# A change to a kernel

A Trainium2 kernel in Tile. Each change is traced through the code before it is run; then its result is given, and at the end why.

## The inputs

From the reference program:

~~~python
D_MODEL = 1024
BATCH = 1
SEQ = 256
DEPTH = 2
N_A_LAYERS = DEPTH // 2
N_B_LAYERS = DEPTH - N_A_LAYERS
RMS_EPS = 1e-6
RET_HEADS = D_MODEL // 256
RET_QK_DIM = D_MODEL // RET_HEADS
RET_V_DIM = 2 * D_MODEL // RET_HEADS
RET_IN_WIDTH = 6 * D_MODEL
RET_CHUNK = 128
RET_ROT_BASE = 10000.0
GN_EPS = 1e-6
ATT_HEADS = 16
ATT_HEAD_DIM = D_MODEL // ATT_HEADS
DIL_GROUPS = ((128, 1), (512, 4), (2048, 16))
N_GROUPS = 3
ATT_BLOCK = 128
ROPE_THETA = 500000.0
ROPE_DIMS = ATT_HEAD_DIM // 4
Q_WIDTH = N_GROUPS * ATT_HEADS * ATT_HEAD_DIM
D_FF = 2816
CONV_WIDTH = 3
MEM_LEN = 256
EPS = 1e-6
GLA_HEADS = 4
GLA_DV = 96
GLA_DK = 48
GLA_QK = GLA_HEADS * GLA_DK
GLA_WIDTH = GLA_HEADS * GLA_DV
GLA_GATE_RANK = 16
GLA_TAU = 16.0
GLA_CHUNK = 64
CONV_WIDTH_2 = 256
CONV_K = 3
MLA_HEADS = 6
MLA_NOPE = 64
MLA_ROPE = 32
MLA_V = 64
MLA_Q_RANK = 256
MLA_KV_RANK = 256
MLA_WIDTH = MLA_HEADS * MLA_V
ROPE_BASE = 10000.0
Q_BLOCK = 128
D_MIX = GLA_WIDTH + CONV_WIDTH_2 + MLA_WIDTH
def setup_inputs(seed=0):
    out = dict(first_inputs(seed))
    for name, value in second_inputs(seed + 1).items():
        if name != "x":
            out[name + "_2"] = value
    return out
def setup_inputs(seed=0):
    import zlib
    import numpy as np
    out = dict(_drawn_inputs(seed))
    spreads = {}
    factors = {'kv_norm': 3.264,
     'norm_ffn_post': 2.89,
     'ffn_conv_b': 2.833,
     'norm_mix_2': 4.492,
     'gla_b_gate_2': 44.078,
     'gla_norm_2': 64.0,
     'mla_q_norm_2': 8.0,
     'mla_kv_norm_2': 8.0,
     'norm_xattn_2': 29.041,
     'norm_mem_2': 27.652,
     'norm_final_2': 7.945}
    for name, (base, spread) in spreads.items():
        noise = np.random.default_rng([zlib.crc32(name.encode()), seed]).standard_normal(out[name].shape)
        drawn = base * np.exp(spread * noise) if base else spread * noise
        out[name] = __import__('jax').numpy.asarray(drawn.astype(out[name].dtype))
    for name, factor in factors.items():
        out[name] = (out[name] * factor).astype(out[name].dtype)
    return out
~~~

## The kernel

This version passes the check below. Parts that the changes do not touch are left out, as marked.

~~~python
from contextlib import ExitStack
import numpy as np
import concourse.bass as bass
import concourse.tile as tile
from concourse import mybir
from concourse._compat import with_exitstack
F32 = mybir.dt.float32
F32R = mybir.dt.float32r
BF16 = mybir.dt.bfloat16
I32 = mybir.dt.int32
AF = mybir.ActivationFunctionType
ALU = mybir.AluOpType
PSUM = bass.MemoryType.PSUM
T = 256
D = 1024
DFF = 2816
NFF = DFF // 128
EPS = 1e-6
NEG = -1.0e30
LNEXP = "natural_log_exp_and_others"
GAINS = {}
_off = 0
# ... lines 23 to 31 left out
NGAIN = _off
def _bc(ap, shape):
    return ap.to_broadcast(shape)
@with_exitstack
def tile_hybrid_decoder(ctx: ExitStack, tc: tile.TileContext, I, out, stages=None):
    nc = tc.nc
    act, dve, pool, pe = nc.scalar, nc.vector, nc.gpsimd, nc.tensor
    cst = ctx.enter_context(tc.tile_pool(name="cst", bufs=1))
    wraw = ctx.enter_context(tc.tile_pool(name="wraw", bufs=3))
    wsp = ctx.enter_context(tc.tile_pool(name="wsp", bufs=5))
    wk = ctx.enter_context(tc.tile_pool(name="wk", bufs=5))
    sm = ctx.enter_context(tc.tile_pool(name="sm", bufs=8))
    acc = ctx.enter_context(tc.tile_pool(name="acc", bufs=4, space=PSUM))
    def stage_pool(stack, name, bufs=1, **kw):
        return stack.enter_context(tc.tile_pool(name=name, bufs=bufs, reuse_waits="tile", **kw))
    class Banks:
        def __init__(self, pl, tags):
            self.pl, self.tags = pl, tags
        def tile(self, shape, dt, tag, name):
            tg, n = self.tags[tag]
            return self.pl.tile(shape, dt, tag=tg, name=name, bufs=n)
    x = [cst.tile([128, D], F32, name=f"x{t}") for t in range(2)]
    ident = cst.tile([128, 128], F32, name="ident")
    gains = cst.tile([128, NGAIN], F32, name="gains")
    nc.sync.dma_start(out=ident, in_=I["c_ident"])
    for t in range(2):
        nc.sync.dma_start(out=x[t], in_=I["x"][t * 128:(t + 1) * 128, :])
    act.dma_start(out=gains, in_=I["gains"])
    mhalf = cst.tile([128, 8], F32, name="mhalf")
    pool.memset(mhalf, -0.5)
    ones = cst.tile([128, 1], F32, name="ones")
    pool.memset(ones, 1.0)
    def gain(name, j):
        o, w = GAINS[name]
        return gains[:, o + j:o + j + 1]
    def wload(pieces, nk, nc_cols, g=None, g0=0):
        raw = wraw.tile([128, 2048], F32, tag="raw", name="raw")
# ... lines 69 to 76 left out
        for k0 in range(0, nk, per):
            n = min(per, nk - k0)
            h = wsp.tile([128, 1024], F32R, tag="h", name="wh")
            l = wsp.tile([128, 1024], F32R, tag="l", name="wl")
# ... lines 81 to 97 left out
    def mm3(ps, xh, xl, wh, wl, first, last, a_form):
        for i, (u, w) in enumerate(((xh, wh), (xl, wh), (xh, wl))):
            lt, r = (u, w) if a_form else (w, u)
            pe.matmul(ps, lhsT=lt, rhs=r, start=first and i == 0, stop=last and i == 2)
    def proj_a(xT, pieces, nk, ncols, g=None, g0=0, split=512, skew=False, finish=None, par=False):
        xh, xl = xT
        ng = ncols // split
        ps = [[acc.tile([128, 512], F32, tag="acc", name="pa") for _ in range(ng)] for _ in range(2)]
        kstep = min(nk, 2048 // ncols) if ncols in (256, 576, 768) else 4
        loaded = []
        for k0 in range(0, nk, kstep):
            n = min(kstep, nk - k0)
            w = wload([p[k0 * 128:(k0 + n) * 128, :] for p in pieces], n, ncols, g, g0 + k0)
            loaded.append((k0, n, w))
        if skew:
            order = [(t, li, k) for t in range(2) for li in range(len(loaded)) for k in range(loaded[li][1])]
        else:
            order = [(t, li, k) for li in range(len(loaded)) for k in range(loaded[li][1]) for t in range(2)]
        for t, li, k in order:
            k0, n, (hs, ls) = loaded[li]
            kk = k0 + k
            ts = slice(t, T, 2) if par else slice(t * 128, (t + 1) * 128)
            for c in range(ng):
                cs = slice(c * split, (c + 1) * split)
                mm3(ps[t][c][:, :split], xh[:, kk, ts], xl[:, kk, ts], hs[k][:, cs], ls[k][:, cs],
                    kk == 0, kk == nk - 1, True)
            if finish and kk == nk - 1:
                finish(t, ps[t])
        return ps
    def proj_b(xT, pieces, nk, ncols, g=None, g0=0):
        xh, xl = xT
        nj = ncols // 128
        ps = [acc.tile([128, 2, 256], F32, tag="acc", name="pb") for _ in range((nj + 1) // 2)]
# ... lines 131 to 139 left out
    def proj_out(zT, src, nk, g, finish):
        zh, zl = zT
        ps = [[acc.tile([128, 512], F32, tag="acc", name="po") for _ in range(2)] for _ in range(2)]
        def mms(t, k0, n, w):
            for c in range(2):
                hs, ls = w[c]
                for k in range(n):
                    kk = k0 + k
                    ts = slice(t * 128, (t + 1) * 128)
                    mm3(ps[t][c], zh[:, kk, ts], zl[:, kk, ts], hs[k], ls[k], kk == 0, kk == nk - 1, True)
        for k0 in range(0, nk, 4):
            w = [wload([src[k0 * 128:(k0 + 4) * 128, c * 512:(c + 1) * 512]], 4, 512, g, k0) for c in range(2)]
            if k0 + 4 < nk:
                for c in range(2):
                    hs, ls = w[c]
                    for k in range(4):
                        kk = k0 + k
                        for t in range(2):
                            ts = slice(t * 128, (t + 1) * 128)
                            mm3(ps[t][c], zh[:, kk, ts], zl[:, kk, ts], hs[k], ls[k], kk == 0, False, True)
            else:
                for t in range(2):
                    mms(t, k0, 4, w)
                    finish(t, ps[t])
    def rstd(ss, n):
        r = sm.tile([128, 8], F32, tag="rs", name="rs")
        pool.tensor_scalar(r[:, :n], ss, EPS, None, ALU.add)
        pool.tensor_tensor(out=r[:, :n], in0=r[:, :n], in1=mhalf[:, :n], op=ALU.pow)
        return r[:, :n]
    def split(hdst, ldst, src):
        act.copy(out=hdst, in_=src)
        dve.tensor_tensor(out=ldst, in0=src, in1=hdst.bitcast(F32), op=ALU.subtract)
    def stats(src):
        scr = wk.tile([128, D], BF16, tag="w", name="sq")
        ss = sm.tile([128, 1], F32, tag="ss", name="ss")
        act.activation(out=scr, in_=src, func=AF.Square, scale=1.0 / 32.0, accum_out=ss)
        return rstd(ss, 1)
    def transpose_in(src, t, pspool, tag, dst):
        dh, dl = dst
        ts = slice(t * 128, (t + 1) * 128)
        for j in range(2):
            ps = pspool.tile([128, 4, 128], F32, tag=tag, name="pt")
            for k in range(4):
                kk = 4 * j + k
                pe.transpose(ps[:, k, :], src[:, kk * 128:(kk + 1) * 128], ident)
            split(dh[:, 4 * j:4 * j + 4, ts], dl[:, 4 * j:4 * j + 4, ts], ps)
    def new_xT(name="xT"):
        return (cst.tile([128, 8, T], F32R, tag=name + "h", name=name + "h"),
                cst.tile([128, 8, T], F32R, tag=name + "l", name=name + "l"))
    def rows(rs, pspool, tag, dst):
        ps = pspool.tile([128, 512], F32, tag=tag, name="prow")
        for t in range(2):
            pe.matmul(ps[:, t * 128:(t + 1) * 128], lhsT=_bc(rs[t], [128, 128]), rhs=ident, start=True, stop=True)
        dve.tensor_copy(out=dst, in_=ps[:, :T])
        return dst
    def post_norm(t, ps, gpost):
        ss = sm.tile([128, 2], F32, tag="ss2", name="ss2")
        r = sm.tile([128, 1], F32, tag="ss", name="pr")
        ds = []
        for c in range(2):
            cs = slice(c * 512, (c + 1) * 512)
            scr = wk.tile([128, 512], BF16, tag="scr", name="scr", bufs=1)
            act.activation(out=scr, in_=ps[c], func=AF.Square, scale=1.0 / 32.0, accum_out=ss[:, c:c + 1])
            d = wk.tile([128, 512], F32, tag="w", name="dx")
# ... lines 204 to 214 left out
    def plain_add(t, ps):
        for c in range(2):
            cs = slice(c * 512, (c + 1) * 512)
            dve.tensor_tensor(out=x[t][:, cs], in0=x[t][:, cs], in1=ps[c], op=ALU.add)
    def load_row(pl, name, j):
        g = pl.tile([128, D], F32, name="grow")
        pool.dma_start(out=g, in_=I[name][j:j + 1, :].partition_broadcast(128)
                       if I[name].shape[0] > 1 else I[name].partition_broadcast(128))
        return g
    def silu_of(dst, src):
        log_sigmoid(dst, src)
        act.activation(out=dst, in_=dst, func=AF.Exp)
        dve.tensor_tensor(out=dst, in0=dst, in1=src, op=ALU.mult)
    def log_sigmoid(dst, src):
        act.activation(out=dst, in_=src, func=AF.Abs)
        act.activation(out=dst, in_=dst, func=AF.Exp, scale=-1.0)
        act.activation(out=dst, in_=dst, func=AF.Ln, bias=1.0)
        dve.scalar_tensor_tensor(out=dst, in0=src, scalar=0.0, in1=dst, op0=ALU.min, op1=ALU.subtract)
    def retention(before_out=None, after=()):
        st = ExitStack()
        zp = stage_pool(st, "rz", side="right")
        inner = ExitStack()
        p1 = stage_pool(inner, "r1")
        p2 = stage_pool(inner, "r2", bufs=2)
        ps = stage_pool(inner, "rps", bufs=4, space=PSUM)
        gpost = load_row(zp, "norm_mix_post", 0)
        cs = p1.tile([128, 2, T], F32, name="cs")
        nc.sync.dma_start(out=cs, in_=I["c_retcs"])
        dec = p1.tile([128, 4, 384], F32, name="dec")
        nc.sync.dma_start(out=dec, in_=I["c_dec"])
        zh = zp.tile([128, 16, T], F32R, name="zh")
        zl = zp.tile([128, 16, T], F32R, name="zl")
        xT = new_xT()
        rs = []
        for t in range(2):
            transpose_in(x[t], t, ps, "wk", xT)
            rs.append(stats(x[t]))
        rbc = rows(rs, ps, "wk", p1.tile([128, T], F32, name="rbc"))
        csr = p1.tile([128, 2, T], F32, name="csr")
        for i in range(2):
            dve.tensor_tensor(out=csr[:, i, :], in0=cs[:, i, :], in1=rbc, op=ALU.mult)
        win = I["ret_w_in"]
        dst = {}
        for h in range(4):
            if h % 2 == 0:
                for nm, base in (("q", 0), ("k", 1024)):
                    bk = proj_b(xT, [win[:, base + h * 256:base + h * 256 + 512]], 8, 512, "ret")
                    o = p1.tile([128, 4, T], F32, tag="qk" + nm, name="qk" + nm)
                    for i in range(2):
                        a = wk.tile([128, 2, T], F32, tag="w", name="ra")
                        b = wk.tile([128, 2, T], F32, tag="w", name="rb")
# ... lines 266 to 271 left out
                for i in range(2):
                    sp = ps.tile([128, 512], F32, tag="wk", name="sp")
# ... lines 274 to 280 left out
                    s = p2.tile([128, 384], F32, tag="st", name="st", bufs=3)
# ... lines 282 to 285 left out
            v = p2.tile([128, 2, 512], F32, tag="v", name="v")
            for t in range(2):
                act.activation(out=v[:, t, :], in_=va[t][0], func=AF.Copy, scale=rs[t])
            yn = p2.tile([128, 2, 512], F32, tag="yn", name="yn")
            for t in range(2):
                y = ps.tile([128, 512], F32, tag="wk", name="y")
# ... lines 292 to 296 left out
                bs = sm.tile([128, 6], F32, tag="bs", name="bs")
                mv = sm.tile([128, 2], F32, tag="mv", name="mv")
# ... lines 299 to 303 left out
            sg = p2.tile([128, 4, T], F32, tag="sg", name="sg")
# ... lines 305 to 308 left out
            for t in range(2):
                ts = slice(t * 128, (t + 1) * 128)
                yt = ps.tile([128, 4, 128], F32, tag="wk", name="yt")
                for f in range(4):
                    pe.transpose(yt[:, f, :], yn[:, t, f * 128:(f + 1) * 128], ident)
                z = wk.tile([128, 4, 128], F32, tag="w", name="z")
# ... lines 315 to 319 left out
        if use:
            use(after)
        st.close()
    def ffn(l):
        st = ExitStack()
        p1 = stage_pool(st, "f1")
        p2 = stage_pool(st, "f2", bufs=4)
        ps = stage_pool(st, "fps", bufs=4, space=PSUM)
        gpost = load_row(p1, "norm_ffn_post", l)
        xT = new_xT()
        rs = []
        for t in range(2):
            transpose_in(x[t], t, ps, "wk", xT)
            rs.append(stats(x[t]))
        rbc = rows(rs, ps, "wk", p1.tile([128, T], F32, name="rbc"))
        tc.keep_in_program_order(act.preload_act_table(AF.Gelu_apprx_tanh))
        dn = [[ps.tile([128, 512], F32, tag="wk", name="dn") for _ in range(2)] for _ in range(2)]
        up, down = I["ffn_w_up"][l], I["ffn_w_down"][l]
        cw, cb = f"cw{l}", f"cb{l}"
        def down_mms(group, finish=None):
            w = [wload([down[u * 256:(u + 1) * 256, :]], 2, 1024) for u, _, _ in group]
            for t in range(2):
                ts = slice(t * 128, (t + 1) * 128)
                for c in range(2):
                    c_ = slice(c * 512, (c + 1) * 512)
                    for (u, h, lo), (wh, wl) in zip(group, w):
                        for i in range(2):
                            mm3(dn[t][c], h[:, i, ts], lo[:, i, ts], wh[i][:, c_], wl[i][:, c_],
                                u == 0 and i == 0, u == 10 and i == 1, True)
                if finish:
                    finish(t)
        pend = []
        for u in range(11):
            bk = proj_b(xT, [up[:, u * 256:(u + 1) * 256], up[:, DFF + u * 256:DFF + (u + 1) * 256]], 8, 512,
                        f"ffn{l}")
            gp = p2.tile([128, 2, T + 2], F32, tag="gp", name="gp")
            dve.memset(gp[:, :, 0:2], 0.0)
            dve.tensor_tensor(out=gp[:, :, 2:], in0=bk[0], in1=_bc(rbc[:, None, :], [128, 2, T]), op=ALU.mult)
            cv = p2.tile([128, 2, T], F32, tag="cv", name="cv")
# ... lines 359 to 367 left out
            a = p2.tile([128, 2, T], F32, tag="a", name="a")
            dve.tensor_tensor(out=a, in0=bk[1], in1=cv, op=ALU.mult)
            ah = p2.tile([128, 2, T], F32R, tag="ah", name="ah")
            al = p2.tile([128, 2, T], F32R, tag="al", name="al")
# ... lines 372 to 378 left out
    def softmax_unit(sp, mask, scale, n0, p2, den, ng):
        s = p2.tile([128, 384], F32, tag="s", name="s")
        for t, (a, b) in enumerate(((0, 128), (128, 384))):
            dve.tensor_tensor_reduce(out=s[:, a:b], in0=sp[:, a:b], in1=mask[:, a:b], scale=-scale, scalar=3.0e38,
                                     op0=ALU.add, op1=ALU.min, accum_out=ng[t])
            act.activation(out=s[:, a:b], in_=s[:, a:b], func=AF.Exp, scale=-1.0, bias=ng[t], accum_out=den[t])
        return s
    def causal_heads(qT, kT, vv, mask, scale, p2, ps, nh, den, ng, finish):
        for h0 in range(0, nh, 4):
            n = min(4, nh - h0)
            o = ps.tile([128, 2, 4, 64], F32, tag="o", name="o")
            for h in range(h0, h0 + n):
                q, k = qT(h), kT(h)
                sp = ps.tile([128, 384], F32, tag="s", name="sp")
# ... lines 393 to 396 left out
                pt = ps.tile([128, 384], F32, tag="t", name="pT")
                for b in range(3):
                    pe.transpose(pt[:, b * 128:(b + 1) * 128], p[:, b * 128:(b + 1) * 128], ident)
                pT = p2.tile([128, 384], F32, tag="pT", name="pTs")
# ... lines 401 to 405 left out
    def rope(dst, nh, lo, half, C, S):
        a = sm.tile([128, 8, 2 * half], F32, tag=f"ropea{half}", name="ropea", bufs=2)[:, :nh, :]
        b = sm.tile([128, 8, 2 * half], F32, tag=f"ropeb{half}", name="ropeb", bufs=2)[:, :nh, :]
        d = dst[:, :, lo:lo + 2 * half]
        dve.tensor_tensor(out=a, in0=d, in1=_bc(C[:, None, :], [128, nh, 2 * half]), op=ALU.mult)
        dve.tensor_tensor(out=b[:, :, :half], in0=d[:, :, half:], in1=_bc(S[:, None, :half], [128, nh, half]),
                          op=ALU.mult)
        dve.tensor_tensor(out=b[:, :, half:], in0=d[:, :, :half], in1=_bc(S[:, None, half:], [128, nh, half]),
                          op=ALU.mult)
        dve.tensor_tensor(out=d, in0=a, in1=b, op=ALU.add)
    def dilated(before_out=None, after=()):
        st = ExitStack()
        zp = stage_pool(st, "az", side="right")
        inner = ExitStack()
        p1 = stage_pool(inner, "a1")
        p2 = stage_pool(inner, "a2", bufs=2)
        ps = Banks(stage_pool(inner, "aps", space=PSUM), {"s": ("s", 2), "t": ("t", 1), "o": ("o", 1), "wk": ("s", 2)})
        gpost = load_row(zp, "norm_mix_post", 1)
        m0 = p1.tile([128, 2, 256], F32, name="m0")
        nc.sync.dma_start(out=m0, in_=I["c_mask0"])
        m12 = p1.tile([128, 2, 128], F32, name="m12")
        nc.sync.dma_start(out=m12, in_=I["c_mask12"])
        rt = p1.tile([128, 2, 2, 16], F32, name="rt")
        nc.sync.dma_start(out=rt, in_=I["c_rope"])
        tc.keep_in_program_order(act.preload_act_table_set(LNEXP))
        zh = zp.tile([128, 8, T], F32R, name="zh")
        zl = zp.tile([128, 8, T], F32R, name="zl")
        xT = new_xT()
        rn = []
        for t in range(2):
            transpose_in(x[t], t, ps, "wk", xT)
            rn.append(stats(x[t]))
        rbc = rows(rn, ps, "wk", p1.tile([128, T], F32, name="rbc"))
        rp = p1.tile([128, 2], F32, name="rp")
        pt = ps.tile([128, 2, 128], F32, tag="t", name="prp")
        for r in range(2):
            pe.transpose(pt[:, r, :], rbc.rearrange("p (i r) -> p r i", r=2)[:, r, :], ident)
        dve.tensor_copy(out=rp, in_=pt[:, :, 0])
        rs = [rp[:, r:r + 1] for r in range(2)]
        wkv, wq = I["att_w_kv"], I["att_w_q"]
        def unit(pieces, g, ncols, finish):
            proj_a(xT, pieces, 8, ncols, g, split=ncols, par=True, skew=False, finish=finish)
        def heads_T(nh, dst):
            def fin(r, ps_, lo=0):
                d = wk.tile([128, 8, 64], F32, tag="w", name="kq")[:, :nh, :]
                act.activation(out=d, in_=ps_[0][:, lo:lo + nh * 64].rearrange("p (h d) -> p h d", h=nh),
                               func=AF.Copy, scale=rs[r])
                rope(d, nh, 0, 8, rt[:, r, 0, :], rt[:, r, 1, :])
                tp = ps.tile([128, 4, 128], F32, tag="t", name="pqk")
                for c in range(nh // 2):
                    pe.transpose(tp[:, c, :], d[:, 2 * c:2 * c + 2, :].rearrange("p h d -> p (h d)"), ident)
                dve.tensor_copy(out=dst[:, :, r * 128:(r + 1) * 128], in_=tp[:, :nh // 2, :])
            return fin
        def soft(sp, mask, dst, ng, den):
            dve.tensor_tensor_reduce(out=dst, in0=sp, in1=mask, scale=-0.125, scalar=3.0e38, op0=ALU.add,
                                     op1=ALU.min, accum_out=ng)
            act.activation(out=dst, in_=dst, func=AF.Exp, scale=-1.0, bias=ng, accum_out=den)
        for qd in range(4):
            cols = [slice(g * 1024 + qd * 256, g * 1024 + qd * 256 + 256) for g in range(3)]
            vcols = [slice(3072 + c.start, 3072 + c.stop) for c in cols]
            den = p2.tile([128, 3, 2, 4], F32, tag="den", name="den")
            ng = p2.tile([128, 3, 2, 4], F32, tag="ng", name="ng")
            kT = p1.tile([128, 4, T], F32, tag="kT", name="kT")
            qT = p1.tile([128, 4, T], F32, tag="qT", name="qT")
            unit([wkv[:, cols[1]], wkv[:, cols[2]]], "kv", 512, heads_T(8, kT))
            unit([wq[:, cols[1]], wq[:, cols[2]]], "attq", 512, heads_T(8, qT))
            p12 = [p2.tile([128, 2, 2, 128], F32, tag="p12", name="p12", bufs=5) for _ in range(4)]
            for g in (1, 2):
                for hp in range(2):
                    sps = [ps.tile([128, 512], F32, tag="s", name="sp") for _ in range(2)]
# ... lines 476 to 485 left out
            v12 = p2.tile([128, 2, 8, 64], F32, tag="v12", name="v12")
            def fin_v(r, ps_, v12=v12):
                act.activation(out=v12[:, r], in_=ps_[0].rearrange("p (h d) -> p h d", h=8), func=AF.Copy, scale=rs[r])
            unit([wkv[:, vcols[1]], wkv[:, vcols[2]]], "kv", 512, fin_v)
            kT0 = p1.tile([128, 2, T], F32, tag="kT0", name="kT0")
            qT0 = p1.tile([128, 2, T], F32, tag="qT0", name="qT0")
            v0 = p2.tile([128, 2, 4, 64], F32, tag="v0", name="v0")
            fk = heads_T(4, kT0)
            def fin_kv(r, ps_, v0=v0, fk=fk):
                act.activation(out=v0[:, r], in_=ps_[0][:, 256:512].rearrange("p (h d) -> p h d", h=4), func=AF.Copy,
                               scale=rs[r])
                fk(r, ps_)
            unit([wkv[:, cols[0]], wkv[:, vcols[0]]], "kv", 512, fin_kv)
            unit([wq[:, cols[0]]], "attq", 256, heads_T(4, qT0))
            p0 = [p2.tile([128, 2, 256], F32, tag="p0", name="p0", bufs=5) for _ in range(4)]
            for h in range(4):
                po, c = (h % 2) * 64, h // 2
                sp = ps.tile([128, 2, 256], F32, tag="s", name="sp0")
# ... lines 504 to 508 left out
            lse = sm.tile([128, 3, 2, 4], F32, tag="lse", name="lse", bufs=2)
            act.activation(out=lse, in_=den, func=AF.Ln)
            dve.tensor_tensor(out=lse, in0=lse, in1=ng, op=ALU.subtract)
            mx = sm.tile([128, 1, 2, 4], F32, tag="mx", name="mx", bufs=2)
# ... lines 513 to 518 left out
            dd = sm.tile([128, 3, 2, 4], F32, tag="dd", name="dd", bufs=2)
# ... lines 520 to 522 left out
            o = ps.tile([128, 2, T], F32, tag="o", name="o")
            for h in range(4):
# ... lines 525 to 530 left out
                tp = ps.tile([128, 2, 2, 128], F32, tag="t", name="pT0")
# ... lines 532 to 534 left out
                t0 = p2.tile([128, 2, 2, 128], F32, tag="pT", name="pT0s")
                act.copy(out=t0, in_=tp)
                tp = ps.tile([128, 2, 2, 128], F32, tag="t", name="pT12")
# ... lines 538 to 540 left out
                t12 = p2.tile([128, 2, 2, 128], F32, tag="pT", name="pT12s")
# ... lines 542 to 557 left out
        if use:
            use(after)
        st.close()
    kvm = {}
    def mem_prep(kvp):
        st = ExitStack()
        p1 = stage_pool(st, "mp1")
        ps = stage_pool(st, "mps", bufs=2, space=PSUM)
        mT = (p1.tile([128, 8, T], F32R, name="mTh"), p1.tile([128, 8, T], F32R, name="mTl"))
        rs = []
        for t in range(2):
            m = p1.tile([128, D], F32, tag="m", name="m")
            nc.sync.dma_start(out=m, in_=I["mem"][t * 128:(t + 1) * 128, :])
            transpose_in(m, t, ps, "wk", mT)
            rs.append(stats(m))
        rbc = rows(rs, ps, "wk", p1.tile([128, T], F32, name="rbcm"))
        def use(items):
            for what, l in items:
                if what == "k":
                    bk = proj_b(mT, [I["mem_wk"][l]], 8, 512, f"mem{l}")
                    k = kvp.tile([128, 4, T], F32, name=f"mk{l}")
                    for i in range(2):
                        dve.tensor_tensor(out=k[:, 2 * i:2 * i + 2, :], in0=bk[i],
                                          in1=_bc(rbc[:, None, :], [128, 2, T]), op=ALU.mult)
                    kvm["k", l] = k
                else:
                    pp = proj_a(mT, [I["mem_wv"][l]], 8, 512, f"mem{l}")
                    v = kvp.tile([128, 2, 512], F32, name=f"mv{l}")
                    for t in range(2):
                        act.activation(out=v[:, t, :], in_=pp[t][0], func=AF.Copy, scale=rs[t])
                    kvm["v", l] = v
            st.close()
        return use
    def mem_attn(l):
        st = ExitStack()
        p1 = stage_pool(st, "ma1")
        p2 = stage_pool(st, "ma2", bufs=2)
        ips = ExitStack()
        ps = stage_pool(ips, "maps", bufs=4, space=PSUM)
        xT = new_xT()
        rs = []
        for t in range(2):
            transpose_in(x[t], t, ps, "wk", xT)
            rs.append(stats(x[t]))
        k, v = kvm["k", l], kvm["v", l]
        zh = p1.tile([128, 4, T], F32R, name="zh")
        zl = p1.tile([128, 4, T], F32R, name="zl")
        sc = 1.0 / 128.0 ** 0.5
        def attend(t, pq):
            ts = slice(t * 128, (t + 1) * 128)
            q = wk.tile([128, 4, 128], F32, tag="w", name="mq")
            act.activation(out=q, in_=pq[0].rearrange("p (h d) -> p h d", h=4), func=AF.Copy, scale=rs[t])
            pt = ps.tile([128, 4, 128], F32, tag="wk", name="mqt")
            for c in range(4):
                pe.transpose(pt[:, c, :], q[:, c, :], ident)
            qT = p2.tile([128, 4, 128], F32, tag="mqT", name="mqT")
            act.copy(out=qT, in_=pt)
            den = sm.tile([128, 4], F32, tag="mden", name="mden", bufs=2)
            ng = sm.tile([128, 4], F32, tag="mng", name="mng", bufs=2)
            o = p2.tile([128, 4, 128], F32, tag="mo", name="mo")
            op = ps.tile([128, 4, 128], F32, tag="wk", name="mop")
            for i in range(2):
                sp = ps.tile([128, 2, T], F32, tag="wk", name="msp")
                for j in range(2):
                    pe.matmul(sp[:, j, :], lhsT=qT[:, 2 * i + j, :], rhs=k[:, 2 * i + j, :], start=True, stop=True)
                dve.tensor_reduce(out=ng[:, 2 * i:2 * i + 2], in_=sp, axis=mybir.AxisListType.X, op=ALU.max)
                dve.tensor_scalar(ng[:, 2 * i:2 * i + 2], ng[:, 2 * i:2 * i + 2], -sc, None, ALU.mult)
                p = p2.tile([128, 2, T], F32, tag="mp", name="mp")
                for j in range(2):
                    h = 2 * i + j
                    act.activation(out=p[:, j, :], in_=sp[:, j, :], func=AF.Exp, scale=sc, bias=ng[:, h:h + 1],
                                   accum_out=den[:, h:h + 1])
                pt = ps.tile([128, 2, 2, 128], F32, tag="wk", name="mpt")
                for j in range(2):
                    for b in range(2):
                        pe.transpose(pt[:, j, b, :], p[:, j, b * 128:(b + 1) * 128], ident)
                pT = p2.tile([128, 2, 2, 128], F32, tag="mpT", name="mpT")
                act.copy(out=pT, in_=pt)
                for j in range(2):
                    for b in range(2):
                        h = 2 * i + j
                        pe.matmul(op[:, h, :], lhsT=pT[:, j, b, :], rhs=v[:, b, h * 128:(h + 1) * 128],
                                  start=b == 0, stop=b == 1)
            dve.reciprocal(out=den, in_=den)
            dve.tensor_tensor(out=o, in0=op, in1=_bc(den[:, :, None], [128, 4, 128]), op=ALU.mult)
            pt = ps.tile([128, 4, 128], F32, tag="wk", name="mot")
            for c in range(4):
                pe.transpose(pt[:, c, :], o[:, c, :], ident)
            split(zh[:, :, ts], zl[:, :, ts], pt)
        proj_a(xT, [I["mem_wq"][l]], 8, 512, f"xa{l}", skew=True, finish=attend)
        ips.close()
        proj_out((zh, zl), I["mem_wo"][l], 4, None, plain_add)
        st.close()
    def mla_tables():
        C = cst.tile([128, 2, 32], F32, name="mlaC")
        S = cst.tile([128, 2, 32], F32, name="mlaS")
        pi = sm.tile([128, 2], I32, tag="pi", name="pi", bufs=1)
        nc.sync.dma_start(out=pi, in_=I["positions"])
        pf = sm.tile([128, 2, 1], F32, tag="pf", name="pf", bufs=1)
        dve.tensor_copy(out=pf, in_=pi[:, :, None])
        frq = sm.tile([128, 1, 16], F32, tag="frq", name="frq", bufs=1)
        nc.sync.dma_start(out=frq, in_=I["c_freq"])
        ang = sm.tile([128, 2, 16], F32, tag="ang", name="ang", bufs=1)
        dve.tensor_tensor(out=ang, in0=_bc(frq, [128, 2, 16]), in1=_bc(pf, [128, 2, 16]), op=ALU.mult)
        two_pi = 2.0 * np.pi
        c1 = 6.28125
        c2 = float(np.float32(np.round((two_pi - c1) * 2.0 ** 21) / 2.0 ** 21))
        c3 = float(np.float32(two_pi - c1 - c2))
        magic = 12582912.0
        lim = float(np.nextafter(np.float32(np.pi), np.float32(0)))
        for i, (shift, add) in enumerate(((0.25, np.pi / 2), (0.0, 0.0))):
            n = sm.tile([128, 2, 16], F32, tag="rn", name="rn", bufs=2)
            r = sm.tile([128, 2, 16], F32, tag="rr", name="rr", bufs=2)
            dve.tensor_scalar(n, ang, 1.0 / two_pi, shift, ALU.mult, ALU.add)
            dve.tensor_scalar(n, n, magic, None, ALU.add)
            dve.tensor_scalar(n, n, -magic, None, ALU.add)
            dve.scalar_tensor_tensor(out=r, in0=n, scalar=-c1, in1=ang, op0=ALU.mult, op1=ALU.add)
            dve.scalar_tensor_tensor(out=r, in0=n, scalar=-c2, in1=r, op0=ALU.mult, op1=ALU.add)
            dve.scalar_tensor_tensor(out=r, in0=n, scalar=-c3, in1=r, op0=ALU.mult, op1=ALU.add)
            dve.tensor_scalar(r, r, float(np.float32(add)), lim, ALU.add, ALU.min)
            dve.tensor_scalar(r, r, -lim, None, ALU.max)
            dst = C if i == 0 else S
            act.activation(out=dst[:, :, 16:32], in_=r, func=AF.Sin)
            dve.tensor_scalar(dst[:, :, 0:16], dst[:, :, 16:32], 1.0 if i == 0 else -1.0, None, ALU.mult)
        return C, S
    def mixer(l, tabs):
        C, S = tabs
        st = ExitStack()
        zp = stage_pool(st, "xz", side="right")
        inner = ExitStack()
        p1 = stage_pool(inner, "x1")
        p2 = stage_pool(inner, "x2", bufs=2)
        ps = Banks(stage_pool(inner, "xps", space=PSUM),
                   {"a": ("a", 2), "b": ("b", 1), "c": ("c", 1), "s": ("c", 1), "t": ("a", 2), "o": ("b", 1)})
        tc.keep_in_program_order(act.preload_act_table_set(LNEXP))
        zh = zp.tile([128, 8, T], F32R, name="zh")
        zl = zp.tile([128, 8, T], F32R, name="zl")
        sizes = {"s6": 1536, "s45": 1152, "m0": 1536, "m1": 1536, "at": 1024, "u": 516, "u2": 512}
        def shared(tag, shape, dt=F32):
            a = p1.tile([128, sizes[tag]], dt, tag=tag, name=tag)
            n = int(np.prod(shape))
            names = "abcd"[:len(shape)]
            pat = f"p ({' '.join(names)}) -> p {' '.join(names)}"
            return a[:, :n].rearrange(pat, **{names[i]: shape[i] for i in range(1, len(shape))})
        tri = p1.tile([128, 2, 128], F32, name="tri")
        nc.sync.dma_start(out=tri, in_=I["c_tri"])
        gm = p1.tile([128, 1, 128], I32, name="gm")
        nc.sync.dma_start(out=gm, in_=I["c_gmask"])
        cmask = p1.tile([128, 384], F32, name="cmask")
        nc.sync.dma_start(out=cmask, in_=I["c_causal"])
        wg = p1.tile([32, 192], F32, name="wg")
# ... lines 709 to 711 left out
        glT = p1.tile([32, T], F32, name="glT")
# ... lines 713 to 717 left out
        at = [at2[:, e] for e in range(2)]
        for e in range(2):
            pool.memset(at[e], 0.0)
        sbd = [p1.tile([128, 2, 192], F32, tag=f"S{c}", name="S") for c in range(3)]
        for c in range(3):
            pool.memset(sbd[c], 0.0)
        xT = new_xT()
        rs = []
        for t in range(2):
            transpose_in(x[t], t, ps, "a", xT)
            rs.append(stats(x[t]))
        rbc = rows(rs, ps, "a", p1.tile([128, T], F32, name="rbc"))
        rbc2 = _bc(rbc[:, None, :], [128, 2, T])
        w = I["w_in"][l]
        gm_ = f"mix{l}"
        qk = shared("s45", (2, 384))
        gv = p1.tile([128, 2, 384], F32, name="gv")
        lr = p1.tile([128, 2, 48], F32, name="lr")
        pa = proj_a(xT, [w[:, 512:784], w[:, 2704:2736]], 8, 304, gm_, split=304, skew=True)
        for t in range(2):
            act.activation(out=lr[:, t, :], in_=pa[t][0][:, 256:304], func=AF.Copy, scale=rs[t])
            act.activation(out=gv[:, t, 128:384], in_=pa[t][0][:, 0:256], func=AF.Copy, scale=rs[t])
        gt = ps.tile([128, 512], F32, tag="a", name="gt")
# ... lines 741 to 743 left out
        zz = ps.tile([128, 2, 192], F32, tag="a", name="zz")
# ... lines 745 to 748 left out
        bb = ps.tile([128, 2, 192], F32, tag="a", name="bb")
        bl = ps.tile([128, 2, 192], F32, tag="b", name="bl")
# ... lines 751 to 753 left out
        dc = ps.tile([128, 2, 2, 2], F32, tag="c", name="dc")
# ... lines 755 to 759 left out
        dcs = p1.tile([128, 2, 4], F32, name="dcs")
# ... lines 761 to 763 left out
        eb = wk.tile([128, 2, 192], F32, tag="w", name="eb")
        enb = wk.tile([128, 2, 192], F32, tag="w", name="enb")
        bs = wk.tile([128, 2, 192], F32, tag="w", name="bsb")
# ... lines 767 to 770 left out
        ee = wk.tile([128, 2, 192], F32, tag="w", name="ee")
# ... lines 772 to 776 left out
        def h4(ap):
            return ap.rearrange("p (h d) -> p h d", h=4)
# ... lines 779 to 783 left out
        qT = shared("u", (2, T))
        kT = shared("u2", (2, T))
        for src, dT in ((qd, qT), (ki, kT)):
            pt = ps.tile([128, 2, T], F32, tag="a", name="gpt")
# ... lines 788 to 792 left out
        for e in range(2):
            p0 = e * 64
            ap = ps.tile([128, 2, 2, 128], F32, tag="b", name="gap")
# ... lines 796 to 803 left out
        for c in range(3):
            r0, t = (c % 2) * 64, c // 2
            up = ps.tile([128, 2, 192], F32, tag="c", name="gup")
# ... lines 807 to 820 left out
        on = p1.tile([128, 2, 4, 96], F32, name="on")
        for t in range(2):
            o = ps.tile([128, 4, 96], F32, tag="b", name="go")
# ... lines 824 to 834 left out
            sq = wk.tile([128, 4, 96], F32, tag="w", name="gsq")
            act.activation(out=sq, in_=o, func=AF.Square, scale=96.0 ** -0.5)
            ss = sm.tile([128, 4], F32, tag="gss", name="gss")
# ... lines 838 to 843 left out
        ssp = ps.tile([128, 4], F32, tag="c", name="ssp")
        sqs = []
        for i in range(2):
            c_ = wk.tile([128, 2, T], F32, tag="w", name="lat")
            dve.tensor_tensor(out=c_, in0=bk[i], in1=rbc2, op=ALU.mult)
            sq = wk.tile([128, 2, T], F32, tag="w", name="lsq")
# ... lines 850 to 855 left out
        sss = sm.tile([128, 4], F32, tag="gss", name="sss")
# ... lines 857 to 860 left out
        vf = p1.tile([128, 2, 6, 64], F32, name="vf")
# ... lines 862 to 877 left out
        mT = []
        for i_, src in enumerate((qf, kf)):
            dT = shared(f"m{i_}", (6, T))
            for i in range(3):
                pt = ps.tile([128, 2, T], F32, tag="a", name="mpt")
# ... lines 883 to 888 left out
        den = sm.tile([128, 2, 8], F32, tag="xden", name="xden", bufs=1)
        ng = sm.tile([128, 2, 8], F32, tag="xng", name="xng", bufs=1)
        def fin(h0, n, o):
            rd = sm.tile([128, 2, 4], F32, tag="rd", name="rd", bufs=2)
            dve.reciprocal(out=rd[:, :, :n], in_=den[:, :, h0:h0 + n])
            for t in range(2):
                dve.tensor_tensor(out=om[:, t, h0:h0 + n, :], in0=o[:, t, :n, :],
                                  in1=_bc(rd[:, t, :n, None], [128, n, 64]), op=ALU.mult)
        causal_heads(lambda h: mT[0][0:96, h, :], lambda h: mT[1][0:96, h, :], lambda h, t: vf[:, t, h, :], cmask,
                     96.0 ** -0.5, p2, ps, 6, den, ng, fin)
        def gates(c0):
            bk = proj_b(xT, [w[:, c0:c0 + 384]], 8, 384, gm_)
            s = shared("at", (3, T))
            for i, n in ((0, 2), (1, 1)):
                g = wk.tile([128, 2, T], F32, tag="w", name="gg")[:, :n, :]
                dve.tensor_tensor(out=g, in0=bk[i][:, :n, :], in1=rbc2[:, :n, :], op=ALU.mult)
                silu_of(s[:, 2 * i:2 * i + n, :], g)
            return s
        def gated(src, s, k0):
            for t in range(2):
                ts = slice(t * 128, (t + 1) * 128)
                pt = ps.tile([128, 4, 128], F32, tag="a", name="pgt")
                fl = src[:, t].rearrange("p h d -> p (h d)")
                for c in range(3):
                    pe.transpose(pt[:, c, :], fl[:, c * 128:(c + 1) * 128], ident)
                z = wk.tile([128, 4, 128], F32, tag="w", name="gz")
                dve.tensor_tensor(out=z[:, :3, :], in0=pt[:, :3, :], in1=s[:, :3, ts], op=ALU.mult)
                split(zh[:, k0:k0 + 3, ts], zl[:, k0:k0 + 3, ts], z[:, :3, :])
# ... lines 917 to 924 left out
        cht = wk.tile([128, 2, T], F32, tag="w", name="cht")
        dve.tensor_tensor(out=cht, in0=bk[0], in1=rbc2, op=ALU.mult)
        dve.tensor_tensor(out=u[:, :, 2:], in0=u[:, :, 2:], in1=cht, op=ALU.mult)
        cg = wk.tile([128, 2, T], F32, tag="w", name="cg")
        dve.tensor_tensor(out=cg, in0=bk[1], in1=rbc2, op=ALU.mult)
        cs_ = wk.tile([128, 2, T], F32, tag="w", name="cs")
        silu_of(cs_, cg)
        dve.tensor_tensor(out=cbt, in0=cbt, in1=cs_, op=ALU.mult)
        cv = wk.tile([128, 2, T], F32, tag="w", name="ccv")
# ... lines 934 to 944 left out
    def proj_mix_out(zT, l):
        zh, zl = zT
        src = I["w_out"][l]
        ps = [[acc.tile([128, 512], F32, tag="acc", name="pm") for _ in range(2)] for _ in range(2)]
# ... lines 949 to 965 left out
    def prep():
        if not kvh:
            kvh.append(ctx.enter_context(tc.tile_pool(name="kvp", bufs=1, reuse_waits="tile")))
        return mem_prep(kvh[0])
# ... lines 970 to 986 left out
    if "fin" in want:
        gf = load_row(ctx.enter_context(tc.tile_pool(name="fin", bufs=1, reuse_waits="tile")), "norm_final", 0)
        for t in range(2):
            r = stats(x[t])
            for c in range(2):
                cs = slice(c * 512, (c + 1) * 512)
                o = wk.tile([128, 512], F32, tag="w", name="fo")
# ... lines 994 to 998 left out
def _cols(v):
    v = np.asarray(v)
    return np.ascontiguousarray(v.reshape(-1, 128).T)
# ... lines 1002 to 1033 left out
    same = (t_ // 64) == (c_ // 64)
# ... lines 1035 to 1072 left out
def kernel(**inputs):
# ... lines 1074 to 1077 left out
    I, feed = {}, {}
    for n, v in arrays.items():
        feed[f"in_{n}_dram"] = v
        I[n] = nc.dram_tensor(f"in_{n}_dram", v.shape, mybir.dt.from_np(v.dtype), kind="ExternalInput").ap()
    out = nc.dram_tensor("out_0_dram", (T, D), F32, kind="ExternalOutput").ap()
# ... lines 1083 to 1087 left out
~~~

## The check

Each version is built for the chip and then run in the instruction-level simulator with its race detector on. The run must end, and the outputs must be finite and agree with the reference within bounds. A version can fail by a data race, a semaphore race, a deadlock, NaN or inf, wrong values, a read of memory that it has not written, or a refusal by the build. The simulator fills memory that was never written with NaN and refuses most reads of bytes that still belong to an earlier tile. Tile gives a tile its slot at its first write; tiles of one tag take their slots in the order in which the code first writes them, while other ready work may be reordered; a deadlock over slots is found when the kernel is built. The race detector takes semaphore waits and drains, with what follows from them, as order. Queue order serves between TensorE's matmuls and transposes, except in the row-tile case below; on another engine it does not order a compute instruction's write after an earlier compute instruction's read, whatever the distance. It also counts as data races, when nothing orders them, two engines on one PSUM bank and 32-partition quadrant, reads included; two matmuls from different row tiles of one tiling mode into one bank and quadrant; and two Pool instructions in which different Q7 cores both read or both write the same 16 partitions, the cores being counted from each operand's start partition. A wait on an engine's compute instruction covers its earlier compute instructions. Most reads of SBUF or PSUM bytes last written under another tensor's name are refused, padding included.

## Change 1, to the kernel above

~~~diff
--- before.py
+++ after.py
@@ -44,12 +44,16 @@
     acc = ctx.enter_context(tc.tile_pool(name="acc", bufs=4, space=PSUM))
     def stage_pool(stack, name, bufs=1, **kw):
         return stack.enter_context(tc.tile_pool(name=name, bufs=bufs, reuse_waits="tile", **kw))
+    bank = ctx.enter_context(tc.tile_pool(name="bank", bufs=1, space=PSUM))
     class Banks:
-        def __init__(self, pl, tags):
-            self.pl, self.tags = pl, tags
+        def __init__(self, **tags):
+            self.tags = {"x0": (0, 1), "x1": (2, 3), "wk": (0, 1, 2, 3), **tags}
+            self.turn = {}
         def tile(self, shape, dt, tag, name):
-            tg, n = self.tags[tag]
-            return self.pl.tile(shape, dt, tag=tg, name=name, bufs=n)
+            ids = self.tags[tag]
+            n = self.turn.get(ids, 0)
+            self.turn[ids] = n + 1
+            return bank.tile(shape, dt, tag=f"b{ids[n % len(ids)]}", name=name)
     x = [cst.tile([128, D], F32, name=f"x{t}") for t in range(2)]
     ident = cst.tile([128, 128], F32, name="ident")
     gains = cst.tile([128, NGAIN], F32, name="gains")
@@ -236,7 +240,7 @@
         inner = ExitStack()
         p1 = stage_pool(inner, "r1")
         p2 = stage_pool(inner, "r2", bufs=2)
-        ps = stage_pool(inner, "rps", bufs=4, space=PSUM)
+        ps = Banks()
         gpost = load_row(zp, "norm_mix_post", 0)
         cs = p1.tile([128, 2, T], F32, name="cs")
         nc.sync.dma_start(out=cs, in_=I["c_retcs"])
@@ -247,9 +251,9 @@
         xT = new_xT()
         rs = []
         for t in range(2):
-            transpose_in(x[t], t, ps, "wk", xT)
+            transpose_in(x[t], t, ps, f"x{t}", xT)
             rs.append(stats(x[t]))
-        rbc = rows(rs, ps, "wk", p1.tile([128, T], F32, name="rbc"))
+        rbc = rows(rs, ps, "x0", p1.tile([128, T], F32, name="rbc"))
         csr = p1.tile([128, 2, T], F32, name="csr")
         for i in range(2):
             dve.tensor_tensor(out=csr[:, i, :], in0=cs[:, i, :], in1=rbc, op=ALU.mult)
@@ -324,16 +328,16 @@
         st = ExitStack()
         p1 = stage_pool(st, "f1")
         p2 = stage_pool(st, "f2", bufs=4)
-        ps = stage_pool(st, "fps", bufs=4, space=PSUM)
+        ps = Banks()
         gpost = load_row(p1, "norm_ffn_post", l)
         xT = new_xT()
         rs = []
         for t in range(2):
-            transpose_in(x[t], t, ps, "wk", xT)
+            transpose_in(x[t], t, ps, f"x{t}", xT)
             rs.append(stats(x[t]))
-        rbc = rows(rs, ps, "wk", p1.tile([128, T], F32, name="rbc"))
+        rbc = rows(rs, ps, "x0", p1.tile([128, T], F32, name="rbc"))
         tc.keep_in_program_order(act.preload_act_table(AF.Gelu_apprx_tanh))
-        dn = [[ps.tile([128, 512], F32, tag="wk", name="dn") for _ in range(2)] for _ in range(2)]
+        dn = [[ps.tile([128, 512], F32, tag=f"x{t}", name="dn") for _ in range(2)] for t in range(2)]
         up, down = I["ffn_w_up"][l], I["ffn_w_down"][l]
         cw, cb = f"cw{l}", f"cb{l}"
         def down_mms(group, finish=None):
@@ -419,7 +423,7 @@
         inner = ExitStack()
         p1 = stage_pool(inner, "a1")
         p2 = stage_pool(inner, "a2", bufs=2)
-        ps = Banks(stage_pool(inner, "aps", space=PSUM), {"s": ("s", 2), "t": ("t", 1), "o": ("o", 1), "wk": ("s", 2)})
+        ps = Banks(s=(2, 3), t=(0,), o=(1,))
         gpost = load_row(zp, "norm_mix_post", 1)
         m0 = p1.tile([128, 2, 256], F32, name="m0")
         nc.sync.dma_start(out=m0, in_=I["c_mask0"])
@@ -433,9 +437,9 @@
         xT = new_xT()
         rn = []
         for t in range(2):
-            transpose_in(x[t], t, ps, "wk", xT)
+            transpose_in(x[t], t, ps, f"x{t}", xT)
             rn.append(stats(x[t]))
-        rbc = rows(rn, ps, "wk", p1.tile([128, T], F32, name="rbc"))
+        rbc = rows(rn, ps, "x0", p1.tile([128, T], F32, name="rbc"))
         rp = p1.tile([128, 2], F32, name="rp")
         pt = ps.tile([128, 2, 128], F32, tag="t", name="prp")
         for r in range(2):
@@ -562,15 +566,15 @@
     def mem_prep(kvp):
         st = ExitStack()
         p1 = stage_pool(st, "mp1")
-        ps = stage_pool(st, "mps", bufs=2, space=PSUM)
+        ps = Banks()
         mT = (p1.tile([128, 8, T], F32R, name="mTh"), p1.tile([128, 8, T], F32R, name="mTl"))
         rs = []
         for t in range(2):
             m = p1.tile([128, D], F32, tag="m", name="m")
             nc.sync.dma_start(out=m, in_=I["mem"][t * 128:(t + 1) * 128, :])
-            transpose_in(m, t, ps, "wk", mT)
+            transpose_in(m, t, ps, f"x{t}", mT)
             rs.append(stats(m))
-        rbc = rows(rs, ps, "wk", p1.tile([128, T], F32, name="rbcm"))
+        rbc = rows(rs, ps, "x0", p1.tile([128, T], F32, name="rbcm"))
         def use(items):
             for what, l in items:
                 if what == "k":
@@ -592,12 +596,11 @@
         st = ExitStack()
         p1 = stage_pool(st, "ma1")
         p2 = stage_pool(st, "ma2", bufs=2)
-        ips = ExitStack()
-        ps = stage_pool(ips, "maps", bufs=4, space=PSUM)
+        ps = Banks(t=(0,), s=(1, 2), o=(3,))
         xT = new_xT()
         rs = []
         for t in range(2):
-            transpose_in(x[t], t, ps, "wk", xT)
+            transpose_in(x[t], t, ps, f"x{t}", xT)
             rs.append(stats(x[t]))
         k, v = kvm["k", l], kvm["v", l]
         zh = p1.tile([128, 4, T], F32R, name="zh")
@@ -607,27 +610,32 @@
             ts = slice(t * 128, (t + 1) * 128)
             q = wk.tile([128, 4, 128], F32, tag="w", name="mq")
             act.activation(out=q, in_=pq[0].rearrange("p (h d) -> p h d", h=4), func=AF.Copy, scale=rs[t])
-            pt = ps.tile([128, 4, 128], F32, tag="wk", name="mqt")
+            pt = ps.tile([128, 4, 128], F32, tag="t", name="mqt")
             for c in range(4):
                 pe.transpose(pt[:, c, :], q[:, c, :], ident)
             qT = p2.tile([128, 4, 128], F32, tag="mqT", name="mqT")
-            act.copy(out=qT, in_=pt)
+            dve.tensor_copy(out=qT, in_=pt)
             den = sm.tile([128, 4], F32, tag="mden", name="mden", bufs=2)
             ng = sm.tile([128, 4], F32, tag="mng", name="mng", bufs=2)
-            o = p2.tile([128, 4, 128], F32, tag="mo", name="mo")
-            op = ps.tile([128, 4, 128], F32, tag="wk", name="mop")
+            ssp = []
             for i in range(2):
-                sp = ps.tile([128, 2, T], F32, tag="wk", name="msp")
+                sp = ps.tile([128, 2, T], F32, tag="s", name="msp")
                 for j in range(2):
                     pe.matmul(sp[:, j, :], lhsT=qT[:, 2 * i + j, :], rhs=k[:, 2 * i + j, :], start=True, stop=True)
-                dve.tensor_reduce(out=ng[:, 2 * i:2 * i + 2], in_=sp, axis=mybir.AxisListType.X, op=ALU.max)
-                dve.tensor_scalar(ng[:, 2 * i:2 * i + 2], ng[:, 2 * i:2 * i + 2], -sc, None, ALU.mult)
+                ssp.append(sp)
+            op = ps.tile([128, 4, 128], F32, tag="o", name="mop")
+            for i in range(2):
+                hs = slice(2 * i, 2 * i + 2)
+                dve.tensor_reduce(out=ng[:, hs], in_=ssp[i], axis=mybir.AxisListType.X, op=ALU.max)
+                dve.tensor_scalar(ng[:, hs], ng[:, hs], -sc, None, ALU.mult)
                 p = p2.tile([128, 2, T], F32, tag="mp", name="mp")
                 for j in range(2):
                     h = 2 * i + j
-                    act.activation(out=p[:, j, :], in_=sp[:, j, :], func=AF.Exp, scale=sc, bias=ng[:, h:h + 1],
+                    act.activation(out=p[:, j, :], in_=ssp[i][:, j, :], func=AF.Exp, scale=sc, bias=ng[:, h:h + 1],
                                    accum_out=den[:, h:h + 1])
-                pt = ps.tile([128, 2, 2, 128], F32, tag="wk", name="mpt")
+                dve.reciprocal(out=den[:, hs], in_=den[:, hs])
+                dve.tensor_tensor(out=p, in0=p, in1=_bc(den[:, hs, None], [128, 2, T]), op=ALU.mult)
+                pt = ps.tile([128, 2, 2, 128], F32, tag="t", name="mpt")
                 for j in range(2):
                     for b in range(2):
                         pe.transpose(pt[:, j, b, :], p[:, j, b * 128:(b + 1) * 128], ident)
@@ -636,16 +644,10 @@
                 for j in range(2):
                     for b in range(2):
                         h = 2 * i + j
-                        pe.matmul(op[:, h, :], lhsT=pT[:, j, b, :], rhs=v[:, b, h * 128:(h + 1) * 128],
+                        pe.matmul(op[:, h, :], lhsT=v[:, b, h * 128:(h + 1) * 128], rhs=pT[:, j, b, :],
                                   start=b == 0, stop=b == 1)
-            dve.reciprocal(out=den, in_=den)
-            dve.tensor_tensor(out=o, in0=op, in1=_bc(den[:, :, None], [128, 4, 128]), op=ALU.mult)
-            pt = ps.tile([128, 4, 128], F32, tag="wk", name="mot")
-            for c in range(4):
-                pe.transpose(pt[:, c, :], o[:, c, :], ident)
-            split(zh[:, :, ts], zl[:, :, ts], pt)
+            split(zh[:, :, ts], zl[:, :, ts], op)
         proj_a(xT, [I["mem_wq"][l]], 8, 512, f"xa{l}", skew=True, finish=attend)
-        ips.close()
         proj_out((zh, zl), I["mem_wo"][l], 4, None, plain_add)
         st.close()
     def mla_tables():
@@ -687,9 +689,9 @@
         inner = ExitStack()
         p1 = stage_pool(inner, "x1")
         p2 = stage_pool(inner, "x2", bufs=2)
-        ps = Banks(stage_pool(inner, "xps", space=PSUM),
-                   {"a": ("a", 2), "b": ("b", 1), "c": ("c", 1), "s": ("c", 1), "t": ("a", 2), "o": ("b", 1)})
-        tc.keep_in_program_order(act.preload_act_table_set(LNEXP))
+        ps = Banks(a=(0, 1), b=(2,), c=(3,), s=(3,), t=(0, 1), o=(2,))
+        if l == 0:
+            tc.keep_in_program_order(act.preload_act_table_set(LNEXP))
         zh = zp.tile([128, 8, T], F32R, name="zh")
         zl = zp.tile([128, 8, T], F32R, name="zl")
         sizes = {"s6": 1536, "s45": 1152, "m0": 1536, "m1": 1536, "at": 1024, "u": 516, "u2": 512}
@@ -724,9 +726,9 @@
         xT = new_xT()
         rs = []
         for t in range(2):
-            transpose_in(x[t], t, ps, "a", xT)
+            transpose_in(x[t], t, ps, f"x{t}", xT)
             rs.append(stats(x[t]))
-        rbc = rows(rs, ps, "a", p1.tile([128, T], F32, name="rbc"))
+        rbc = rows(rs, ps, "x0", p1.tile([128, T], F32, name="rbc"))
         rbc2 = _bc(rbc[:, None, :], [128, 2, T])
         w = I["w_in"][l]
         gm_ = f"mix{l}"
~~~

### Trace

1. Hunks in order.
 - Preamble: a ctx-level PSUM pool `bank` (bufs=1). `Banks` maps a tag to bank ids and rotates with `turn`; tiles get tags b0 to b3.
 - retention: `ps = Banks()`; transposes on x0/x1, `rows` on x0, the rest on wk=(0,1,2,3).
 - ffn: the same start; `dn[t]` moves to tag `x{t}`.
 - dilated: s=(2,3), t=(0,), o=(1,).
 - mem_prep: x0/x1.
 - mem_attn: t=(0,), s=(1,2), o=(3,); `ips` goes; scores hoisted; p scaled by 1/den; the PV product has its operands swapped; the final transposes and tile `mo` go.
 - mixer: a and t=(0,1), b and o=(2,), c and s=(3,); the table preload happens only for l == 0.
 Partly left out: _constants, _gains, attend, causal_heads, dilated, ffn, host_arrays, kernel, mem_attn, post_norm, proj_b, proj_mix_out, retention, wload. Those lines are not guessed at.

2. PSUM space. `acc` has 4 slots of one bank; its largest shape is 512 fp32 = 2 KiB. `bank` has four tags of one slot each, and the largest tile is again 512 fp32 per partition. That is 4 + 4 = 8 banks, and the Trainium skill (PSUM page) gives 8. The pools rps, fps, aps, mps, maps and xps have all been removed, so nothing else printed asks for PSUM. It fits exactly.

3. `Banks` as Python. `tile` refers to `bank`, a local of the enclosing function, so the method closes over it. `ids` is a tuple, hashable; mixer's a, t and x0 are the equal tuple (0,1) and share one counter. Printed calls pass shape, dtype, tag and name, which fits the signature. `transpose_in` and `rows` pass the same four.

4. Can strict rotation deadlock where a free slot formerly served? That needs a tile whose bank-mate is first written, in code order, before the tile's own last read. Each stage is checked for it.

5. retention. x0 gives banks 0,1; x1 gives 2,3; `rows` is turn 2 of (0,1), bank 0. The wk key starts at 0: head 0 has sp 0,1; y 2,3; yt 0,1. Head 1 has no sp, which only even heads take: y 2,3; yt 0,1. Head 2 has sp 2,3; y 0,1; yt 2,3, and head 3 has y 0,1; yt 2,3. Each is a per-iteration tile; sp feeds `s` before y's product, y feeds `yn` before yt, and yt feeds `z`. A bank-mate comes four tiles later, after those uses as far as printed.

6. ffn. Turns of (0,1): transposes 0,1; rows bank 0; dn[0][0] bank 1; dn[0][1] bank 0. Turns of (2,3): transposes, then dn[1] on 2,3. Do two dn tiles share a bank? No: 1,0,2,3. They live from u=0 to u=10, and ffn's printed code allocates no other `ps` tile in that time. rbc's copy precedes dn[0][1]'s first matmul in code. The next stage's x0 transposes wait only for dn[0], whose readers come earlier in code. Closed.

7. dilated. s and x1 are the same key: two transposes, then pairs on 2,3. `sps` is two tiles per (g,hp), always 2 and 3; sp0 is four per qd, also even, so the pairs stay apart. With `po = (h % 2) * 64` the head rows alternate, and neighbouring sp0 tiles also fall in different banks. prp and the later t tiles use bank 0 after `rows` is copied. o holds bank 1 over the head loop, in which the printed tiles are pT0 and pT12 on bank 0. The multiplicities equal the former slot counts.

8. mem_prep. Its transposes take 0,1 then 2,3, rows takes 0. It runs after the stage's loop: formerly mps (2) beside acc (4) and rps or aps (4) would have needed 10 banks, so the stage's PSUM was already given up. `use` takes its PSUM from acc. No held tile is in its way.

9. mixer. Turns of (0,1): two transposes, rows 0, gt 1, zz 0, bb 1, gpt 0, gpt 1. gt must be read before bb, zz before the first gpt, bb before the second. eb, enb, bsb and ee are all allocated before the gpt loop, and qd and ki, which feed gpt, come from that chain; the exact lines are left out, but the printed order is consistent with it. mpt gives six turns, each evacuated in its iteration. `causal_heads` uses o on 2, s on 3, t on 0/1; b and c tiles are earlier. Tags b and c had one slot each before, so their order is unchanged.

10. mem_attn slots. Transposes 0,1 and 2,3; mqt 0; msp 1 and 2; mpt 0 twice; mop 3. For t=1 the same banks. mqt is copied to qT before mpt is written; mpt i=0 is copied to pT before i=1; both msp are read by the reduce and Exp of the same call; mop is read by `split` last. With `skew=True`, attend(0) stands before t=1's matmuls. The key (1,2) starts at 0, so the two msp never coincide. No cycle.

11. mem_attn arithmetic. p is [query, j, key]; den[:, hs] is per query and head, so `_bc(den[:, hs, None], [128, 2, T])` scales rows correctly. pT[:, j, b, :] is [key, query]; v[:, b, h*128:...] is [key, dim]. The Trainium skill's tensor engine page gives lhsT.T @ rhs, so op[:, h, :] = [dim, query], summed over b. zh[:, h, ts] wants [dim, query]: the old transpose of o gave exactly that. Values agree up to fp32 rounding.

12. Accumulation and initial writes. Head h runs b=0 (start) and b=1 before the next head's start. Per the PSUM page a start clears bits of the bank, not data, so finished heads keep their sums. All 4×128 columns of op are written before `split`. den[:, hs] is written by two Exp accumulators before the reciprocal; i=1 touches other columns.

13. Engine legality. The new `dve.tensor_copy` reads PSUM and writes SBUF. The new multiply has both inputs in SBUF starting at partition 0, so the differing-quadrant hazard is absent. `split(op)` reads PSUM on ScalarE, then VectorE subtracts, one PSUM input; VectorE needs `hdst`, hence is ordered behind ScalarE, and same-bank reads do not overlap. New operands are F32 on both matmul sides, as before.

14. Preload only at l == 0. Could Exp or Ln run with a wrong set at l = 1? The skill's ScalarE page says a compiler pass places a load before an activation that needs one, and mem_attn between uses Exp, Copy and Square, so it affects time rather than values. Closed by that pass.

15. Removal of `ips.close()`. It released PSUM for nobody in `proj_out`, which uses acc. SBUF falls by tag `mo`. Nothing printed still names `ips` or `mo`.

16. Weighing. No fault was followed to an end. The riskiest new access is dn[0][1] on bank 0 and dn[0][0] on bank 1 beside the rotated x0 turns, and the rotation of mixer's a; the odd turn after `rows` still gives dn four distinct banks, and mixer's tiles are consumed before their bank-mates. The remaining doubt sits in omitted mixer lines. The forecast is a pass.

Verdict before the run: it passes the check (chance of passing: 86 in 100).

### Result

The version passed the check.

## Why change 1 passed

A near version deadlocked:

~~~text
DeadlockException: Deadlock detected!
Tile mpt_11593 (needed by I-11594, InstMatmult from kernel.py::636) is waiting for a slot of tag 'b1' of pool 'bank' (bufs=1); all of that tag's slots are held by mop_11565.
Tile wh_11873 (needed by I-11875, InstActivation from kernel.py::93) is waiting for a slot of tag 'h' of pool 'wsp' (bufs=5); all of that tag's slots are held by wh_11703, wh_11707, wh_11713, wh_11717, wh_11865.
Tile raw_12000 (needed by I-12001, InstDMACopy from kernel.py::77) is waiting for a slot of tag 'raw' (without tag= or offset=, a tile's tag is its name) of pool 'wraw' (bufs=3); all of that tag's slots are held by raw_11862, raw_11877, raw_11986.
[cut]
~~~

From that version to this one (the hunks that bear on the fault; 2 others are left out):

~~~diff
--- before.py
+++ after.py
@@ -597,5 +597,5 @@
         p1 = stage_pool(st, "ma1")
         p2 = stage_pool(st, "ma2", bufs=2)
-        ps = Banks()
+        ps = Banks(t=(0,), s=(1, 2), o=(3,))
         xT = new_xT()
         rs = []
@@ -611,25 +611,30 @@
             q = wk.tile([128, 4, 128], F32, tag="w", name="mq")
             act.activation(out=q, in_=pq[0].rearrange("p (h d) -> p h d", h=4), func=AF.Copy, scale=rs[t])
-            pt = ps.tile([128, 4, 128], F32, tag="wk", name="mqt")
+            pt = ps.tile([128, 4, 128], F32, tag="t", name="mqt")
             for c in range(4):
                 pe.transpose(pt[:, c, :], q[:, c, :], ident)
             qT = p2.tile([128, 4, 128], F32, tag="mqT", name="mqT")
-            act.copy(out=qT, in_=pt)
+            dve.tensor_copy(out=qT, in_=pt)
             den = sm.tile([128, 4], F32, tag="mden", name="mden", bufs=2)
             ng = sm.tile([128, 4], F32, tag="mng", name="mng", bufs=2)
-            o = p2.tile([128, 4, 128], F32, tag="mo", name="mo")
-            op = ps.tile([128, 4, 128], F32, tag="wk", name="mop")
+            ssp = []
             for i in range(2):
-                sp = ps.tile([128, 2, T], F32, tag="wk", name="msp")
+                sp = ps.tile([128, 2, T], F32, tag="s", name="msp")
                 for j in range(2):
                     pe.matmul(sp[:, j, :], lhsT=qT[:, 2 * i + j, :], rhs=k[:, 2 * i + j, :], start=True, stop=True)
-                dve.tensor_reduce(out=ng[:, 2 * i:2 * i + 2], in_=sp, axis=mybir.AxisListType.X, op=ALU.max)
-                dve.tensor_scalar(ng[:, 2 * i:2 * i + 2], ng[:, 2 * i:2 * i + 2], -sc, None, ALU.mult)
+                ssp.append(sp)
+            op = ps.tile([128, 4, 128], F32, tag="o", name="mop")
+            for i in range(2):
+                hs = slice(2 * i, 2 * i + 2)
+                dve.tensor_reduce(out=ng[:, hs], in_=ssp[i], axis=mybir.AxisListType.X, op=ALU.max)
+                dve.tensor_scalar(ng[:, hs], ng[:, hs], -sc, None, ALU.mult)
                 p = p2.tile([128, 2, T], F32, tag="mp", name="mp")
                 for j in range(2):
                     h = 2 * i + j
-                    act.activation(out=p[:, j, :], in_=sp[:, j, :], func=AF.Exp, scale=sc, bias=ng[:, h:h + 1],
+                    act.activation(out=p[:, j, :], in_=ssp[i][:, j, :], func=AF.Exp, scale=sc, bias=ng[:, h:h + 1],
                                    accum_out=den[:, h:h + 1])
-                pt = ps.tile([128, 2, 2, 128], F32, tag="wk", name="mpt")
+                dve.reciprocal(out=den[:, hs], in_=den[:, hs])
+                dve.tensor_tensor(out=p, in0=p, in1=_bc(den[:, hs, None], [128, 2, T]), op=ALU.mult)
+                pt = ps.tile([128, 2, 2, 128], F32, tag="t", name="mpt")
                 for j in range(2):
                     for b in range(2):
~~~

Why it holds: the easiest place to break was `mop`, which stays live from its first matmul at i=0 until `split(zh[:, :, ts], zl[:, :, ts], op)`. The line that protects it is `ps = Banks(t=(0,), s=(1, 2), o=(3,))`, together with the tags "t", "s" and "o": inside `attend`, `mop` is alone on b3, while `mpt` and `mqt` take b0 and the two `msp` take b1 and b2.

The near version had `ps = Banks()` and tag "wk" for all of them, so the four banks went round strictly. In the t=0 call the turns are mqt b0, mop b1, msp b2, mpt b3, msp b0, mpt b1. The second `mpt` needs b1, but `mop` gives it up only after matmuls that need `pT`, which is copied from that `mpt`. The message names this pair: `mpt_11593` waits for 'b1', held by `mop_11565`. The waits for 'h' and 'raw' are likely queued behind it.

The deciding rule comes from the code (one slot per tag, fixed rotation) and the check's text, and the message confirms it: a bank-mate must not be first written before a tile's last read when that read depends on the bank-mate. The near version deadlocked at the build, so it produced no program.

On a chip. No chip run of this version is shown, and a pass in the simulator leaves that open.

The trace in hindsight. The forecast was right. Step 4 stated the deciding test and step 10 applied it where the near version broke: "mpt 0 twice; mop 3". Step 1's list of functions partly left out is wrong: `mem_attn` and its `attend` are printed in full, and `mixer`, much of which is left out, is missing from it. Recounted: 4 + 4 = 8 banks; `dn` on 1, 0, 2, 3; mixer's (0,1) turns 0, 1, 0, 1, 0, 1, 0, 1 through the second gpt.

Step 16 chose `dn` and mixer's "a" as riskiest; the near run points to `mop` instead. Step 8's "It runs after the stage's loop", step 9's gt/zz/bb chain and step 14's stage order rest on left-out lines. The pass settles the doubt over the slot orders, at the build, and, in the simulator only, the doubt over omitted mixer lines.

To carry over. When PSUM tiles move from a pool of free slots to a fixed bank rotation, write out the bank of each tile() call in order, and check that no accumulator's bank comes round again before its last read.
